# Reordering of the K/Q block evacuations around layer 1's attention, self-ordering waits on ScalarE, and a rework of the MoE overflow path

A Trainium2 kernel in raw Bass, reviewed for correctness before it was run.

## The reference

~~~python
import math
import jax, jax.numpy as jnp
from jax import lax
import numpy as np
D_MODEL = 1024
BATCH = 1
SEQ = 256
DEPTH = 2
N_A_LAYERS = DEPTH // 2
N_B_LAYERS = DEPTH - N_A_LAYERS
HGRN_HEADS = 8
HGRN_DK = D_MODEL // HGRN_HEADS
HGRN_DV = D_MODEL // HGRN_HEADS
HGRN_CHUNK = 64
DIFF_HEADS = 8
DIFF_DH = D_MODEL // (2 * DIFF_HEADS)
DIFF_DV = 2 * DIFF_DH
Q_BLOCK = 128
N_EXPERTS = 16
N_GROUPS = 4
EXPERTS_PER_GROUP = N_EXPERTS // N_GROUPS
TOP_K = 2
D_EXPERT = 512
MOE_BLOCK = 128
DEEPNORM_ALPHA = (2.0 * DEPTH) ** 0.25
DEEPNORM_BETA = (8.0 * DEPTH) ** -0.25
LN_EPS = 1e-5
RMS_EPS = 1e-6
kernel_name = "yoco_hgrn2_diffattn_grouped_moe"
def layer_norm(x, g, b):
    xf = x.astype(jnp.float32)
    mu = jnp.mean(xf, axis=-1, keepdims=True)
    var = jnp.mean(jnp.square(xf - mu), axis=-1, keepdims=True)
    return ((xf - mu) * lax.rsqrt(var + LN_EPS) * g + b).astype(x.dtype)
def rms_norm(xf, g):
    return xf * lax.rsqrt(jnp.mean(jnp.square(xf), axis=-1, keepdims=True) + RMS_EPS) * g
def hgrn2_mixer(x, w_in, lb, norm_g, w_out):
    B, S, _ = x.shape
    H, DK, DV, C = HGRN_HEADS, HGRN_DK, HGRN_DV, HGRN_CHUNK
    f32 = jnp.float32
    proj = jnp.einsum('bsd,de->bse', x, w_in)
    q, fl, v, g = jnp.split(proj, 4, axis=-1)
    f = lb + (1.0 - lb) * jax.nn.sigmoid(fl.astype(f32))
    log_f = jnp.log(f)
    k = 1.0 - f
    def to_chunks(t):
        return t.astype(f32).reshape(B, S // C, C, H, t.shape[-1] // H).transpose(1, 0, 3, 2, 4)
    causal = jnp.tril(jnp.ones((C, C), dtype=bool))
    def step(state, inp):
        qc, kc, vc, lfc = inp
        b = jnp.cumsum(lfc, axis=2)
        ref = b[:, :, C // 2 - 1:C // 2, :]
        scores = jnp.einsum('bhtd,bhsd->bhts', qc * jnp.exp(b - ref), kc * jnp.exp(ref - b))
        scores = jnp.where(causal, scores, 0.0)
        o = (jnp.einsum('bhts,bhsv->bhtv', scores, vc)
             + jnp.einsum('bhtd,bhdv->bhtv', qc * jnp.exp(b), state))
        b_last = b[:, :, -1:, :]
        new_state = (jnp.exp(b_last)[:, :, 0, :, None] * state
                     + jnp.einsum('bhsd,bhsv->bhdv', kc * jnp.exp(b_last - b), vc))
        return new_state, o
    state0 = jnp.zeros((B, H, DK, DV), f32)
    _, o = lax.scan(step, state0, (to_chunks(q), to_chunks(k), to_chunks(v), to_chunks(log_f)))
    o = o.transpose(1, 0, 3, 2, 4).reshape(B, S, H, DV)
    o = rms_norm(o, norm_g).reshape(B, S, H * DV) * jax.nn.sigmoid(g.astype(f32))
    return jnp.einsum('bse,ed->bsd', o.astype(x.dtype), w_out)
def shared_kv(x, kv_w):
    B, S, _ = x.shape
    kv = jnp.einsum('bsd,de->bse', x, kv_w)
    kpart, vpart = jnp.split(kv, [2 * DIFF_HEADS * DIFF_DH], axis=-1)
    k = kpart.reshape(B, S, DIFF_HEADS, 2, DIFF_DH).transpose(0, 2, 3, 1, 4)
    v = vpart.reshape(B, S, DIFF_HEADS, DIFF_DV).transpose(0, 2, 1, 3)
    return k, v
def diff_attention(x, k, v, w_q, lam, subln_g, w_out, lambda_init):
    B, S, _ = x.shape
    H, DH, DV = DIFF_HEADS, DIFF_DH, DIFF_DV
    NB = S // Q_BLOCK
    q = jnp.einsum('bsd,de->bse', x, w_q).reshape(B, S, H, 2, DH).transpose(0, 2, 3, 1, 4)
    q = q * (DH ** -0.5)
    lamf = lam.astype(jnp.float32)
    lam_val = (jnp.exp(jnp.sum(lamf[0] * lamf[1])) - jnp.exp(jnp.sum(lamf[2] * lamf[3]))
               + lambda_init)
    q_blocks = q.reshape(B, H, 2, NB, Q_BLOCK, DH).transpose(3, 0, 1, 2, 4, 5)
    kpos = jnp.arange(S)
    def attend(inp):
        qb, bi = inp
        qpos = bi * Q_BLOCK + jnp.arange(Q_BLOCK)
        s = jnp.einsum('bhcqd,bhckd->bhcqk', qb, k).astype(jnp.float32)
        s = jnp.where(kpos[None, :] <= qpos[:, None], s, -jnp.inf)
        p = jax.nn.softmax(s, axis=-1)
        a = p[:, :, 0] - lam_val * p[:, :, 1]
        return jnp.einsum('bhqk,bhkv->bhqv', a.astype(v.dtype), v)
    o = lax.map(attend, (q_blocks, jnp.arange(NB)))
    o = o.transpose(1, 0, 3, 2, 4).reshape(B, S, H, DV).astype(jnp.float32)
    o = rms_norm(o, subln_g) * (1.0 - lambda_init)
    return jnp.einsum('bse,ed->bsd', o.reshape(B, S, H * DV).astype(x.dtype), w_out)
def moe_ffn(x, router_w, router_b, w_gate, w_up, w_down):
    B, S, D = x.shape
    NB = S // MOE_BLOCK
    xb = x.reshape(B, NB, MOE_BLOCK, D).transpose(1, 0, 2, 3).reshape(NB, B * MOE_BLOCK, D)
    expert_group = jnp.arange(N_EXPERTS) // EXPERTS_PER_GROUP
    def block(xt):
        probs = jax.nn.softmax((xt @ router_w).astype(jnp.float32), axis=-1)
        sel = probs + router_b
        gscore = lax.top_k(sel.reshape(-1, N_GROUPS, EXPERTS_PER_GROUP), TOP_K)[0].sum(-1)
        gbest = jnp.argmax(gscore, axis=-1)
        in_group = expert_group[None, :] == gbest[:, None]
        _, idx = lax.top_k(jnp.where(in_group, sel, -jnp.inf), TOP_K)
        gates = jnp.take_along_axis(probs, idx, axis=-1)
        gates = gates / jnp.sum(gates, axis=-1, keepdims=True)
        comb = jnp.sum(jax.nn.one_hot(idx, N_EXPERTS, dtype=jnp.float32) * gates[..., None], axis=1)
        h = (jax.nn.silu(jnp.einsum('td,edf->tef', xt, w_gate))
             * jnp.einsum('td,edf->tef', xt, w_up))
        h = h * comb[:, :, None].astype(h.dtype)
        return jnp.einsum('tef,efd->td', h, w_down)
    y = lax.map(block, xb)
    return y.reshape(NB, B, MOE_BLOCK, D).transpose(1, 0, 2, 3).reshape(B, S, D)
def setup_inputs(seed: int = 0) -> dict:
    key = jax.random.key(seed)
    ks = jax.random.split(key, 20)
    D = D_MODEL
    nrm = jax.random.normal
    f32 = jnp.float32
    d_a = HGRN_HEADS * HGRN_DK
    d_bq = 2 * DIFF_HEADS * DIFF_DH
    d_bv = DIFF_HEADS * DIFF_DV
    return {
        "x": nrm(ks[0], (BATCH, SEQ, D), f32),
        "a_w_in": nrm(ks[1], (N_A_LAYERS, D, 4 * d_a), f32) * D ** -0.5,
        "a_lb": nrm(ks[2], (N_A_LAYERS + 1, d_a), f32) * 0.1,
        "a_norm_g": 1.0 + 0.02 * nrm(ks[3], (N_A_LAYERS, HGRN_HEADS, HGRN_DV), f32),
        "a_w_out": nrm(ks[4], (N_A_LAYERS, d_a, D), f32) * d_a ** -0.5 * DEEPNORM_BETA,
        "kv_w": nrm(ks[5], (D, d_bq + d_bv), f32) * D ** -0.5,
        "b_w_q": nrm(ks[6], (N_B_LAYERS, D, d_bq), f32) * D ** -0.5,
        "b_lam": nrm(ks[7], (N_B_LAYERS, 4, DIFF_DH), f32) * 0.1,
        "b_subln_g": 1.0 + 0.02 * nrm(ks[8], (N_B_LAYERS, DIFF_DV), f32),
        "b_w_out": nrm(ks[9], (N_B_LAYERS, d_bv, D), f32) * d_bv ** -0.5 * DEEPNORM_BETA,
        "ln1_g": 1.0 + 0.02 * nrm(ks[10], (DEPTH, D), f32),
        "ln1_b": 0.02 * nrm(ks[11], (DEPTH, D), f32),
        "ln2_g": 1.0 + 0.02 * nrm(ks[12], (DEPTH, D), f32),
        "ln2_b": 0.02 * nrm(ks[13], (DEPTH, D), f32),
        "router_w": nrm(ks[14], (D, N_EXPERTS), f32) * D ** -0.5,
        "router_b": 0.01 * nrm(ks[15], (N_EXPERTS,), f32),
        "moe_w_gate": nrm(ks[16], (DEPTH, N_EXPERTS, D, D_EXPERT), f32) * D ** -0.5,
        "moe_w_up": nrm(ks[17], (DEPTH, N_EXPERTS, D, D_EXPERT), f32) * D ** -0.5,
        "moe_w_down": nrm(ks[18], (DEPTH, N_EXPERTS, D_EXPERT, D), f32) * D_EXPERT ** -0.5 * DEEPNORM_BETA,
    }
def reference(x, a_w_in, a_lb, a_norm_g, a_w_out, kv_w, b_w_q, b_lam, b_subln_g, b_w_out,
              ln1_g, ln1_b, ln2_g, ln2_b, router_w, router_b, moe_w_gate, moe_w_up, moe_w_down):
    lb_all = jnp.cumsum(jax.nn.softmax(a_lb.astype(jnp.float32), axis=0), axis=0)
    k_sh, v_sh = None, None
    for l in range(DEPTH):
        if l < N_A_LAYERS:
            mix = hgrn2_mixer(x, a_w_in[l], lb_all[l], a_norm_g[l], a_w_out[l])
        else:
            if l == N_A_LAYERS:
                k_sh, v_sh = shared_kv(x, kv_w)
            j = l - N_A_LAYERS
            lambda_init = 0.8 - 0.6 * math.exp(-0.3 * l)
            mix = diff_attention(x, k_sh, v_sh, b_w_q[j], b_lam[j], b_subln_g[j], b_w_out[j],
                                 lambda_init)
        x = layer_norm(DEEPNORM_ALPHA * x + mix, ln1_g[l], ln1_b[l])
        ffn = moe_ffn(x, router_w, router_b, moe_w_gate[l], moe_w_up[l], moe_w_down[l])
        x = layer_norm(DEEPNORM_ALPHA * x + ffn, ln2_g[l], ln2_b[l])
    return x
_drawn_inputs = setup_inputs
def setup_inputs(seed=0):
    import zlib
    import numpy as np
    out = dict(_drawn_inputs(seed))
    spreads = {}
    factors = {'a_norm_g': 4.729, 'b_subln_g': 5.101}
    for name, (base, spread) in spreads.items():
        noise = np.random.default_rng([zlib.crc32(name.encode()), seed]).standard_normal(out[name].shape)
        drawn = base * np.exp(spread * noise) if base else spread * noise
        out[name] = __import__('jax').numpy.asarray(drawn.astype(out[name].dtype))
    for name, factor in factors.items():
        out[name] = (out[name] * factor).astype(out[name].dtype)
    return out
~~~

## The kernel before

This version deadlocked:

~~~text
DeadlockException: Deadlock detected!
simulate(): machine quiescent with 65 timeline(s) still parked — deadlock:
  core 0 I-1364: parked on SemWait { wait: SyncWait { sync_type: semaphore, id: 120, ant_name: Some("proj_ready"), wait_mode: sem_ge_imm, wait_value: Some(28), wait_reg: None }, receive_overhead_ns: 7 }
  core 0 I-1366: parked on DeviceAcquire { device: Engine { engine: DVE, component: WAIT_STAGE }, role: OTHER, parts: DeviceParts { mask: 65535, mode: 0 } }
  core 0 I-1368: parked on DeviceAcquire { device: Engine { engine: DVE, component: WAIT_STAGE }, role: OTHER, parts: DeviceParts { mask: 65535, mode: 0 } }
  core 0 I-1369: parked on DeviceAcquire { device: Engine { engine: DVE, component: WAIT_STAGE }, role: OTHER, parts: DeviceParts { mask: 65535, mode: 0 } }
  core 0 I-1371: parked on DeviceAcquire { device: Engine { engine: DVE, component: WAIT_STAGE }, role: OTHER, parts: DeviceParts { mask: 65535, mode: 0 } }
  core 0 I-1373: parked on DeviceAcquire { device: Engine { engine: DVE, component: WAIT_STAGE }, role: OTHER, parts: DeviceParts { mask: 65535, mode: 0 } }
  core 0 I-1375: parked on DeviceAcquire { device: Engine { engine: DVE, component: WAIT_STAGE }, role: OTHER, parts: DeviceParts { mask: 65535, mode: 0 } }
  core 0 I-1376: parked on DeviceAcquire { device: Engine { engine: DVE, component: WAIT_STAGE }, role: OTHER, parts: DeviceParts { mask: 65535, mode: 0 } }
[cut]
~~~

Parts that the change does not touch are left out, as marked.

~~~python
import math
from contextlib import ExitStack
import concourse.bass as bass
from concourse import mybir
F32 = mybir.dt.float32
BF16 = mybir.dt.bfloat16
I32 = mybir.dt.int32
ALU = mybir.AluOpType
ACT = mybir.ActivationFunctionType
AX = mybir.AxisListType
P = 128
D = 1024
T = 256
TT = T // P
KT = D // P
LAYERS = 2
HEADS = 8
CHUNK = 64
DH = 64
E = 16
GROUPS = 4
F = 512
FT = F // P
SLOTS = 64
PAIRS = E // 2
COLS = 512
ALPHA = (2.0 * LAYERS) ** 0.25
LAMBDA_INIT = 0.8 - 0.6 * math.exp(-0.3 * 1)
LN_EPS = 1e-5
RMS_EPS = 1e-6
BIG = 1e30
SCALE = DH ** -0.5
RING = 2
(V0, V1, HP0, HP1, HP2, HP3, G0, G1, AO0, AO1,
 K0, Q0, K1, Q1, BV0, BV1, BO0, BO1) = range(18)
HP = [HP0, HP1, HP2, HP3]
XT_BANK, GU_BANK, YT_BANK, YS_BANK = 4, 5, 6, 7
def build(nc, ins, out):
    ctx = ExitStack()
    with ctx:
        def sb(name, shape, dt=F32):
            return ctx.enter_context(nc.sbuf_tensor(name, shape, dt))
        def sem(name):
            return ctx.enter_context(nc.semaphore(name))
# ... lines 45 to 125 left out
        ps = ctx.enter_context(nc.psum_tensor("ps", [P, 8, COLS], F32))
# ... lines 127 to 232 left out
        def _(sp):
# ... lines 234 to 255 left out
            wg, wu, wd = ins["moe_w_gate"], ins["moe_w_up"], ins["moe_w_down"]
            def load_expert(layer, e, which, index):
                pick_e = (lambda w: w[layer, bass.ds(index, 1)].rearrange("one (k p) n -> p (one k) n", p=P))
                if which == 0:
# ... lines 260 to 297 left out
        def _(pool):
# ... lines 299 to 303 left out
            step(pool.memset(ones[:, :], 1.0))
            pool.affine_select(out=ident[:, :], in_=ones[:, :], compare_op=ALU.is_equal, fill=0.0,
                               base=0, pattern=[[-1, P]], channel_multiplier=1).then_inc(consts_ready, 1)
            pool.affine_select(out=later[:, :], in_=ones[:, :], compare_op=ALU.is_gt, fill=0.0,
# ... lines 308 to 323 left out
            step(pool.memset(slot[:, :, :], -1.0))
            step(pool.memset(gate[:, :, :], 0.0))
            pool.memset(scm, 0.0).then_inc(consts_ready, 1)
            for hp in range(4):
                pool.wait_ge(ex_ready, hp + 1)
                pool.wait_ge(kk_ready, hp + 1)
                if hp:
                    pool.wait_ge(kbt_ps, hp)
                pool.tensor_tensor(ke, kk, e2, ALU.mult).then_inc(pool_step, 1)
                pool.tensor_tensor(kb, kk, e4, ALU.mult).then_inc(pool_step, 1)
                steps[0] += 2
                pool.wait_ge(pool_step, steps[0])
                for h in range(2):
                    at = h * T
                    pool.tensor_scalar(kbs[:, h, 0:CHUNK], kb[:, at:at + CHUNK],
                                       e3[:, at + 2 * CHUNK - 1:at + 2 * CHUNK], None, ALU.mult)
                    last = pool.tensor_copy(kbs[:, h, CHUNK:P], kb[:, at + CHUNK:at + P])
                last.then_inc(k_ready, 1)
            def overflow(e, count, i, done):
                with pool.If(count > 1):
                    with pool.Fori(1, count, 1):
                        pool.wait_ge(op_ready, done)
                        pool.wait_ge(slots_ready, layer + 1)
                        pool.tensor_tensor(o_pick_g, o_pick, gate[:, :, bass.ds(2 * i + e, 1)].to_broadcast([P, TT, SLOTS]),
                                           ALU.mult).then_inc(opg_ready, 1)
                        pool.reg_add(done, done, 1)
            done = pool.alloc_register("pool_done")
            pool.reg_mov(done, 1)
            for layer in range(LAYERS):
                pool.wait_ge(slots_ready, layer + 1)
                if layer:
                    pool.wait_ge(put_ps, (PAIRS + 1) * layer)
                pool.memset(pick_g[:, :, :, :], 0.0).then_inc(pickg_ready, 1)
                with pool.Fori(0, PAIRS, 1) as i:
                    count_a = pool.value_load(chunks[0:1, bass.ds(2 * i, 1)], min_val=0, max_val=T // SLOTS)
                    count_b = pool.value_load(chunks[0:1, bass.ds(2 * i + 1, 1)], min_val=0, max_val=T // SLOTS)
                    overflow(0, count_a, i, done)
                    pool.wait_ge(put_ps, (PAIRS + 1) * layer + i + 1)
                    pool.wait_ge(pick_ready, (2 * PAIRS + 2) * layer + 2 * i + 2)
                    pool.wait_ge(slots_ready, layer + 1)
                    for e in range(2):
                        last = pool.tensor_tensor(pick_g[:, :, e, :], pick_ab[e],
                                                  gate[:, :, bass.ds(2 * i + e, 1)].to_broadcast([P, TT, SLOTS]),
                                                  ALU.mult)
                    last.then_inc(pickg_ready, 1)
                    overflow(1, count_b, i, done)
        @block.scalar
        def _(act):
            def load_ln(i):
                layer, which = divmod(i, 2)
                for j, name in enumerate(("g", "b")):
                    row = ins[f"ln{which + 1}_{name}"][layer:layer + 1, :]
                    act.dma_start(ln_gb[:, j, :], row.broadcast_to([P, D])).then_inc(ln_in, 16)
            act.dma_start(prow[0:16, :], ins["a_lb"].rearrange("l (h d) -> (l h) d", d=P)).then_inc(small_in, 16)
            act.dma_start(prow[16:24, :], ins["a_norm_g"][0]).then_inc(small_in, 16)
            act.dma_start(prow[24:25, :], ins["b_subln_g"]).then_inc(small_in, 16)
            act.dma_start(lam_in[:, :, :].rearrange("p a d -> p (a d)"),
                           ins["b_lam"].rearrange("l a d -> l (a d)").broadcast_to([P, 4 * DH])).then_inc(small_in, 16)
            act.dma_start(router[:, :, :], ins["router_w"].rearrange("(k p) e -> p k e", p=P)).then_inc(router_in, 16)
            act.dma_start(router_bias[:, :], ins["router_b"].rearrange("(a e) -> a e", a=1)
                           .broadcast_to([P, E])).then_inc(router_in, 16)
# ... lines 385 to 389 left out
            def transposed(call, scale=None):
                for i, bank in enumerate((0, 2)):
                    act.wait_ge(tp_ready, 4 * call + bank + 1)
                    if scale is None:
                        nc.scalar.activation(xT[:, 2 * bank:2 * bank + 2, :].rearrange("p k t -> p (k t)"),
                                             ps[:, bank, :], ACT.Copy).then_inc(xT_act, 1)
                    else:
                        for j in range(2):
                            last = nc.scalar.activation(xT[:, 2 * bank + j, :], ps[:, bank, j * T:(j + 1) * T],
                                                        ACT.Identity, scale=scale(2 * bank + j))
                        last.then_inc(xT_act, 1)
            def take(n, j, dst, sem_done, func=ACT.Copy):
                act.wait_ge(proj_ready, 2 * n + j + 1)
                nc.scalar.activation(dst, ps[:, 4 + 2 * (n % 2) + j, :], func).then_inc(sem_done, 1)
            def heads_out(k):
                act.wait_ge(o_ps, k + 1)
                hp = k % 4
                bank = 3 if k < 4 else 2 + k % 2
                junk = f if k < 4 else mix[:, 6, :]
                src = ps[:, bank, :].rearrange("p (h t d) -> p h t d", h=2, t=TT)
                for h in range(2):
                    for t in range(TT):
                        at = 2 * hp + h
                        nc.scalar.activation(junk[:, (2 * h + t) * P:(2 * h + t + 1) * P], src[:, h, t, :], ACT.Square,
                                             accum_out=ss[:, t * HEADS + at:t * HEADS + at + 1])
                last = nc.scalar.activation(o[:, :, 2 * hp * P:(2 * hp + 2) * P].rearrange("p t (h d) -> p h t d", h=2),
                                            src, ACT.Copy)
                last.then_inc(o_ready, 1)
            def root(i, width):
                act.wait_ge(var_ready, i + 1)
                nc.scalar.activation(rs[:, 1, 0:width], rs[:, 0, 0:width], ACT.Sqrt).then_inc(root_ready, 1)
# ... lines 421 to 426 left out
            for n in (V0, V1):
                take(n, 0, v[:, 0, n * COLS:(n + 1) * COLS], v_act)
            for hp in range(4):
                take(HP[hp], 0, sg, sg_ready, ACT.Sigmoid)
                act.wait_ge(f_ready, hp + 1)
                nc.scalar.activation(lf, f, ACT.Ln).then_inc(lf_ready, 1)
# ... lines 433 to 443 left out
                nc.scalar.activation(kbT[:, :, :].rearrange("p h d -> p (h d)"), ps[:, 1, 0:2 * P],
                                     ACT.Copy).then_inc(kbt_ready, 1)
            for i, n in enumerate((G0, G1)):
                for j in range(2):
                    take(n, j, g[:, j, i * COLS:(i + 1) * COLS], g_ready, ACT.Sigmoid)
# ... lines 449 to 451 left out
            def moe(layer):
                def overflow(count, done):
                    with act.If(count > 1):
                        with act.Fori(1, count, 1):
                            act.wait_ge(oxe_ps, done)
                            nc.scalar.activation(o_xe[:, :, :].rearrange("p k s -> p (k s)"), ps[:, XT_BANK, :],
                                                 ACT.Copy).then_inc(oxe_ready, 1)
                            act.wait_ge(ogu_ps, done)
                            nc.scalar.activation(silu[:, :], ps[:, GU_BANK, 0:FT * SLOTS],
                                                 ACT.Silu).then_inc(osilu_ready, 1)
                            act.reg_add(done, done, 1)
                def take_xe(e, value):
                    act.wait_ge(xe_ps, value)
                    nc.scalar.activation(xe[e].rearrange("p k s -> p (k s)"), ps[:, XT_BANK, :],
                                         ACT.Copy).then_inc(xe_ready, 1)
                g0 = (2 * PAIRS + 1) * layer
                act.wait_ge(slots_ready, layer + 1)
                take_xe(0, g0 + 1)
                with act.Fori(0, PAIRS, 1) as i:
                    count_a = act.value_load(chunks[0:1, bass.ds(2 * i, 1)], min_val=0, max_val=T // SLOTS)
                    count_b = act.value_load(chunks[0:1, bass.ds(2 * i + 1, 1)], min_val=0, max_val=T // SLOTS)
                    for e, count in enumerate((count_a, count_b)):
                        overflow(count, done)
                        act.wait_ge(gu_ps, 2 * (PAIRS * layer + i) + 1 + e)
                        nc.scalar.activation(silu[:, :], ps[:, GU_BANK, 0:FT * SLOTS],
                                             ACT.Silu).then_inc(silu_ready, 1)
                        take_xe(1 - e, g0 + 2 * i + 2 + e)
            def router_exp(layer):
                act.wait_ge(logit_ready, layer + 1)
                nc.scalar.activation(rt[:, 1, :], rt[:, 0, :], ACT.Exp).then_inc(rexp_ready, 1)
            done = act.alloc_register("act_done")
            act.reg_mov(done, 1)
            root(next(roots), TT)
            transposed(2)
            reload_ln(1)
            router_exp(0)
            moe(0)
            root(next(roots), TT)
            transposed(3)
            reload_ln(2)
            for i, n in enumerate((K0, Q0, K1, Q1)):
                dst = (kT, qT)[i % 2]
                take(n, 0, dst[:, 4 * (i // 2):4 * (i // 2) + 2, :].rearrange("p h t -> p (h t)"), kq_act)
            def probabilities(h):
                u = h % 2
                act.wait_ge(s_ready, h + 1)
                if h >= 2:
                    act.wait_ge(a_ready, h - 1)
                for c in range(2):
                    for qt, (lo, hi) in enumerate(((0, P), (P, 3 * P))):
                        at = 2 * qt + c
                        last = nc.scalar.activation(s_ex[:, u, c, lo:hi], s_in[:, u, c, lo:hi], ACT.Exp,
                                                    bias=amx[:, u, at:at + 1], scale=SCALE,
                                                    accum_out=asum[:, u, at:at + 1])
                last.then_inc(p_ready, 1)
            for h in range(4):
                probabilities(h)
            take(BV0, 0, v[:, 0, 0:COLS], v_act)
            for h in range(4, 6):
                probabilities(h)
            take(BV1, 0, v[:, 0, COLS:D], v_act)
            for h in range(6, 8):
                probabilities(h)
            for hp in range(4):
                for h in (2 * hp, 2 * hp + 1):
                    act.wait_ge(at_ps, h + 1)
                    nc.scalar.activation(aT[:, h % 2, 0:3, :].rearrange("p s n -> p (s n)"), ps[:, h % 2, 0:3 * P],
                                         ACT.Copy).then_inc(at_ready, 1)
                if hp:
                    heads_out(4 + hp - 1)
            heads_out(7)
            root(next(roots), 2 * HEADS)
            transposed(4, lambda k: pcol[:, 24:25])
            root(next(roots), TT)
            transposed(5)
            reload_ln(3)
            router_exp(1)
            moe(1)
            root(next(roots), TT)
        @block.vector
        def _(dve):
            V = nc.vector
# ... lines 534 to 538 left out
            def transposed(call, scale=None):
                for bank in (1, 3):
                    dve.wait_ge(tp_ready, 4 * call + bank + 1)
                    if scale is None:
                        V.tensor_copy(xT[:, 2 * bank:2 * bank + 2, :].rearrange("p k t -> p (k t)"),
                                      ps[:, bank, :]).then_inc(xT_dve, 1)
                    else:
                        for j in range(2):
                            last = V.tensor_scalar(xT[:, 2 * bank + j, :], ps[:, bank, j * T:(j + 1) * T],
                                                   scale(2 * bank + j), None, ALU.mult)
                        last.then_inc(xT_dve, 1)
            def take(n, j, dst, sem_done):
                dve.wait_ge(proj_ready, 2 * n + j + 1)
                V.tensor_copy(dst, ps[:, 4 + 2 * (n % 2) + j, :]).then_inc(sem_done, 1)
            def rstd(i, width):
                dve.wait_ge(root_ready, i + 1)
# ... lines 555 to 656 left out
            def rms(call, pairs):
                dve.wait_ge(o_ready, pairs)
                V.tensor_scalar(rs[:, 0, :], ss[:, :], 1.0 / P, RMS_EPS, ALU.mult, ALU.add).then_inc(var_ready, 1)
                step(rstd(call, 2 * HEADS))
# ... lines 661 to 675 left out
            def route(layer):
                N = TT * E
# ... lines 678 to 700 left out
                NG = TT * GROUPS
# ... lines 702 to 714 left out
                pick_first(tg(gs), GROUPS, first_g[:, :], (m2, tg(rg[:, 9, 0:NG]), tg(rg[:, 10, 0:NG])), tg(ohg))
                g4 = ohg.unsqueeze(2).to_broadcast([P, NG, 4])
                pen = rg[:, 11, 0:NG]
                V.tensor_scalar(pen, ohg, BIG, -BIG, ALU.mult, ALU.add)
                step(V.tensor_tensor(tmp_a.rearrange("p (g e) -> p g e", e=4),
                                     sel.rearrange("p (g e) -> p g e", e=4), g4, ALU.mult))
                step(V.tensor_tensor(selm.rearrange("p (g e) -> p g e", e=4), tmp_a.rearrange("p (g e) -> p g e", e=4),
                                     pen.unsqueeze(2).to_broadcast([P, NG, 4]), ALU.add))
                pick_first(te(selm), E, first_e[:, :], (m2, te(tmp_a), te(tmp_b)), te(oh1))
                step(V.scalar_tensor_tensor(selm, oh1, -BIG, selm, ALU.mult, ALU.add))
# ... lines 725 to 729 left out
                step(V.reciprocal(rg[:, 1, 0:TT], m2))
                V.tensor_tensor(gate[:, :, 0:E], te(pm), rg[:, 1, 0:TT].unsqueeze(2).to_broadcast([P, TT, E]), ALU.mult)
                dve.wait_ge(rank_ps, layer + 1)
                step(V.scalar_tensor_tensor(tmp_a, ps[:, GU_BANK, 0:N], 1.0, both, ALU.add, ALU.mult))
# ... lines 734 to 736 left out
                for c in range(2, T // SLOTS):
                    step(V.tensor_scalar(count_f[0:1, 2, :], count_f[0:1, 0, :], float(c * SLOTS), None, ALU.is_gt))
                    step(V.tensor_tensor(count_f[0:1, 1, :], count_f[0:1, 1, :], count_f[0:1, 2, :], ALU.add))
                V.tensor_scalar(chunks[:, :], count_f[0:1, 1, :], 1.0, None, ALU.add).then_inc(slots_ready, 1)
                dve.wait_ge(slots_ready, layer + 1)
            def moe(layer):
                def pick_expert(e, index):
                    V.tensor_tensor(pick_ab[e], iota[:, 0:SLOTS].unsqueeze(1).to_broadcast([P, TT, SLOTS]),
                                    slot[:, :, bass.ds(index, 1)].to_broadcast([P, TT, SLOTS]),
                                    ALU.is_equal).then_inc(pick_ready, 1)
                def overflow(count, done, index):
                    with dve.If(count > 1):
                        with dve.Fori(1, count, 1) as c:
                            dve.wait_ge(o_free, done)
                            V.tensor_tensor(o_pick, iota[:, bass.ds(SLOTS * c, SLOTS)].unsqueeze(1)
                                            .to_broadcast([P, TT, SLOTS]),
                                            slot[:, :, bass.ds(index, 1)].to_broadcast([P, TT, SLOTS]),
                                            ALU.is_equal).then_inc(op_ready, 1)
                            dve.wait_ge(osilu_ready, done)
                            V.tensor_tensor(o_hT[:, :], ps[:, GU_BANK, FT * SLOTS:2 * FT * SLOTS], silu[:, :],
                                            ALU.mult).then_inc(oh_done, 1)
                            dve.wait_ge(oput_ps, done)
                            V.tensor_copy(o_put[:, :], ps[0:SLOTS, XT_BANK, 0:T]).then_inc(oput_done, 1)
                            dve.wait_ge(oyt_ps, done)
                            V.tensor_copy(o_yT[:, :, :].rearrange("p k s -> p (k s)"), ps[:, YT_BANK, :]
                                          ).then_inc(oyt_done, 1)
                            dve.wait_ge(oys_ps, done)
                            V.tensor_copy(o_ys[:, 0:COLS], ps[0:SLOTS, YS_BANK, :])
                            V.tensor_copy(o_ys[:, COLS:D], ps[0:SLOTS, GU_BANK, :]).then_inc(oys_done, 1)
                            dve.reg_add(done, done, 1)
                def combine(index):
                    dve.wait_ge(ys_ps, 2 * index + 1)
                    V.tensor_copy(ys[:, 0:COLS], ps[:, YS_BANK, :]).then_inc(ys_done, 1)
                    dve.wait_ge(put_ps, index + 1)
                    V.tensor_copy(put[:, :], ps[:, YT_BANK, 0:T]).then_inc(put_done, 1)
                    dve.wait_ge(ys_ps, 2 * index + 2)
                    V.tensor_copy(ys[:, COLS:D], ps[:, YS_BANK, :]).then_inc(ys_done, 1)
                V.memset(yT[:, :, :, :], 0.0).then_inc(yt_done, 1)
                V.memset(hT[:, :, :], 0.0).then_inc(h_done, 1)
                for e in range(2):
                    pick_expert(e, e)
                with dve.Fori(0, PAIRS, 1) as i:
                    count_a = dve.value_load(chunks[0:1, bass.ds(2 * i, 1)], min_val=0, max_val=T // SLOTS)
                    count_b = dve.value_load(chunks[0:1, bass.ds(2 * i + 1, 1)], min_val=0, max_val=T // SLOTS)
                    for e, count in enumerate((count_a, count_b)):
                        overflow(count, done, 2 * i + e)
                        n = 2 * (PAIRS * layer + i) + 1 + e
                        dve.wait_ge(silu_ready, n)
# ... lines 785 to 792 left out
                                      ).then_inc(yt_done, 1)
                combine((PAIRS + 1) * layer + PAIRS)
                dve.wait_ge(acc_ps, (PAIRS + 1) * (layer + 1))
                for t in range(TT):
                    for j in range(2):
                        cols = x[:, t, j * COLS:(j + 1) * COLS]
                        last = V.scalar_tensor_tensor(cols, cols, ALPHA, ps[:, 2 * t + j, :], ALU.mult, ALU.add)
                step(last)
            done = dve.alloc_register("dve_done")
            dve.reg_mov(done, 1)
            dve.wait_ge(router_in, 32)
            route(0)
            moe(0)
            layer_norm()
            transposed(3)
            for i, n in enumerate((K0, Q0, K1, Q1)):
                dst = (kT, qT)[i % 2]
                take(n, 1, dst[:, 4 * (i // 2) + 2:4 * (i // 2) + 4, :].rearrange("p h t -> p (h t)"), kq_dve)
            def masked_scores(h):
                u = h % 2
                dve.wait_ge(s_ps, h + 1)
                if h >= 2:
                    dve.wait_ge(p_ready, h - 1)
                V.tensor_tensor(s_in[:, u, :, 0:3 * P], ps[:, 2 * u:2 * u + 2, 0:3 * P],
                                amask[:, :].unsqueeze(1).to_broadcast([P, 2, 3 * P]), ALU.add).then_inc(s_ready_raw, 1)
                dve.wait_ge(s_ready_raw, h + 1)
                V.reduce_max(amx[:, u, 0:2], s_in[:, u, :, 0:P], axis=AX.X)
                step(V.reduce_max(amx[:, u, 2:4], s_in[:, u, :, P:3 * P], axis=AX.X))
                V.tensor_scalar(amx[:, u, :], amx[:, u, :], -SCALE, None, ALU.mult).then_inc(s_ready, 1)
            def weights(h):
                u = h % 2
                dve.wait_ge(p_ready, h + 1)
                step(V.reciprocal(arec[:, u, :], asum[:, u, :]))
                r = arec[:, u, :].rearrange("p (t c) -> p t c", c=2)
                step(V.tensor_scalar(r[:, :, 1:2], r[:, :, 1:2], lam[:, 4:5], None, ALU.mult))
                spans = ((0, 1), (1, 3))
                def tiles(c, lo, hi):
                    return s_ex[:, u, c, lo * P:hi * P].rearrange("p (s n) -> p s n", n=P)
                a = o3[:, :, h * P:(h + 1) * P]
                for t, (lo, hi) in enumerate(spans):
                    last = V.tensor_scalar(a[:, lo:hi, :], tiles(0, lo, hi), arec[:, u, 2 * t:2 * t + 1],
                                           None, ALU.mult)
                step(last)
                for t, (lo, hi) in enumerate(spans):
                    last = V.scalar_tensor_tensor(a[:, lo:hi, :], tiles(1, lo, hi), arec[:, u, 2 * t + 1:2 * t + 2],
                                                  a[:, lo:hi, :], ALU.mult, ALU.add)
                last.then_inc(a_ready, 1)
            masked_scores(0)
            for h in range(1, HEADS):
                masked_scores(h)
                weights(h - 1)
                if h == 4:
                    take(BV0, 1, v[:, 1, 0:COLS], v_dve)
                if h == 6:
                    take(BV1, 1, v[:, 1, COLS:D], v_dve)
            weights(HEADS - 1)
            rms(next(roots), 8)
            for t in range(TT):
                oh, r = by_head(t)
                V.tensor_tensor(oh, oh, r, ALU.mult).then_inc(o_done[t], 1)
            transposed(4, lambda k: pcol[:, 24:25])
            residual_projection(BO0)
            residual_projection(BO1)
            dve.wait_ge(res_done, 8)
            layer_norm()
            transposed(5)
            route(1)
            moe(1)
            layer_norm()
        @block.tensor
        def _(pe):
            mm = nc.tensor.matmul
            def transposes(call, src):
                for t in range(TT):
                    for k in range(KT):
                        at = (k % 2) * T + t * P
                        last = nc.tensor.transpose(ps[:, k // 2, at:at + P], src[:, t, k * P:(k + 1) * P], ident[:, :])
                        if t == 1 and k % 2:
                            last.then_inc(tp_ready, 1)
# ... lines 872 to 879 left out
            def free(n, j):
                if (n - 2, j) in taken and n not in (K0, Q0):
                    pe.wait_ge(*taken[n - 2, j])
            def arrive(n):
                pe.wait_ge(dense_in[n % RING], 32 * dense_use(n))
            def rows(n, j):
                free(n, j)
                for k in range(KT):
                    last = mm(ps[:, 4 + 2 * (n % 2) + j, :], xT[:, k, j * P:(j + 1) * P], dense[:, n % RING, k, :],
                              start=k == 0, stop=k == KT - 1)
                last.then_inc(proj_ready, 1)
# ... lines 891 to 899 left out
            pe.wait_ge(small_in, 64)
            nc.tensor.transpose(ps[:, 7, 0:25], prow[:, :], ident[0:25, 0:25]).then_inc(pcol_ready, 1)
            pe.wait_ge(x_in, 32)
            for _ in transposes(0, x):
# ... lines 904 to 922 left out
            def states(hp):
                pe.wait_ge(kbt_ready, hp + 1)
                if hp == 0:
                    pe.wait_ge(v_act, 2)
                    pe.wait_ge(v_dve, 2)
                else:
                    pe.wait_ge(st_ready, hp)
# ... lines 930 to 933 left out
            def outputs(hp):
                pe.wait_ge(scm_ready, hp + 1)
                pe.wait_ge(st_ready, hp + 1)
                if hp:
                    pe.wait_ge(o_ready, hp)
                for h in range(2):
                    head = (2 * hp + h) * P
# ... lines 941 to 970 left out
            def moe(layer):
# ... lines 972 to 982 left out
                N = TT * E
# ... lines 984 to 986 left out
                mm(ps[:, GU_BANK, N:N + E], ones[:, :], both[:, 0:E], start=True, stop=False)
                mm(ps[:, GU_BANK, N:N + E], ones[:, :], both[:, E:N], start=False, stop=True).then_inc(rank_ps, 1)
                def gather(onehot):
                    for k in range(KT):
                        for t in range(TT):
                            last = mm(ps[:, XT_BANK, k * SLOTS:(k + 1) * SLOTS], x[:, t, k * P:(k + 1) * P],
                                      onehot[:, t, :], start=t == 0, stop=t == TT - 1)
                    return last
                def gate_up(e, tokens):
                    for w, base in ((w_gate, 0), (w_up, FT)):
                        for j in range(FT):
                            at = (base + j) * SLOTS
                            for k in range(KT):
                                last = mm(ps[:, GU_BANK, at:at + SLOTS], w[:, e, k, j * P:(j + 1) * P],
                                          tokens[:, k, :], start=k == 0, stop=k == KT - 1)
                    return last
                def down(e, h):
                    for k in range(KT):
                        for j in range(FT):
                            last = mm(ps[:, YT_BANK, k * SLOTS:(k + 1) * SLOTS], w_down[:, e, j, k * P:(k + 1) * P],
                                      h[:, j * SLOTS:(j + 1) * SLOTS], start=j == 0, stop=j == FT - 1)
                    return last
                def add_up(matrix, rows_):
                    for t in range(TT):
                        for j in range(2):
                            last = mm(ps[:, 2 * t + j, :], matrix[:, t * P:(t + 1) * P], rows_[:, j * COLS:(j + 1) * COLS],
                                      start=False, stop=True, skip_group_check=True)
                    return last
                def overflow(e, count, pair, done):
                    with pe.If(count > 1):
                        with pe.Fori(1, count, 1):
                            g1 = (2 * PAIRS + 1) * layer
                            pe.wait_ge(xe_ready, g1 + 2 * i + 1 + e)
                            pe.wait_ge(op_ready, done)
                            gather(o_pick).then_inc(oxe_ps, 1)
                            pe.wait_ge(gate_in[e], 16 * pair + 16)
                            pe.wait_ge(up_in[e], 16 * pair + 16)
                            pe.wait_ge(h_done, g1 + 2 * i + 1 + e)
                            pe.wait_ge(oxe_ready, done)
                            gate_up(e, o_xe).then_inc(ogu_ps, 1)
                            pe.wait_ge(opg_ready, done)
                            pe.wait_ge(consts_ready, 1)
                            for t in range(TT):
                                last = nc.tensor.transpose(ps[0:SLOTS, XT_BANK, t * P:(t + 1) * P], o_pick_g[:, t, :],
                                                           ident[:, :])
                            last.then_inc(oput_ps, 1)
                            pe.wait_ge(down_in[e], 16 * pair + 16)
                            pe.wait_ge(yt_done, g1 + 2 * i + 1 + e)
                            pe.wait_ge(oh_done, done)
                            down(e, o_hT).then_inc(oyt_ps, 1)
                            pe.wait_ge(oyt_done, done)
                            if e:
                                pe.wait_ge(ys_done, 2 * ((PAIRS + 1) * layer + i) + 2)
                            for k in range(KT):
                                bank = (YS_BANK, GU_BANK)[k // 4]
                                last = nc.tensor.transpose(ps[0:SLOTS, bank, (k % 4) * P:(k % 4 + 1) * P], o_yT[:, k, :],
                                                           ident[:, :])
                            last.then_inc(oys_ps, 1)
                            pe.wait_ge(oput_done, done)
                            pe.wait_ge(oys_done, done)
                            add_up(o_put, o_ys).then_inc(o_free, 1)
                            pe.reg_add(done, done, 1)
                def turn(index, half):
                    for k in range(4):
                        last = nc.tensor.transpose(ps[:, YS_BANK, k * P:(k + 1) * P],
                                                   yT[:, 4 * half + k, :, :].rearrange("p e s -> p (e s)"), ident[:, :])
                    last.then_inc(ys_ps, 1)
                def turn_picks():
                    for t in range(TT):
                        last = nc.tensor.transpose(ps[:, YT_BANK, t * P:(t + 1) * P],
                                                   pick_g[:, t, :, :].rearrange("p e s -> p (e s)"), ident[:, :])
                    last.then_inc(put_ps, 1)
                g0 = (2 * PAIRS + 1) * layer
                c0 = (PAIRS + 1) * layer
                k0 = (2 * PAIRS + 2) * layer
                pe.wait_ge(slots_ready, layer + 1)
                pe.wait_ge(pick_ready, k0 + 1)
                gather(pick_ab[0]).then_inc(xe_ps, 1)
                with pe.Fori(0, PAIRS, 1) as i:
                    count_a = pe.value_load(chunks[0:1, bass.ds(2 * i, 1)], min_val=0, max_val=T // SLOTS)
                    count_b = pe.value_load(chunks[0:1, bass.ds(2 * i + 1, 1)], min_val=0, max_val=T // SLOTS)
                    pair = PAIRS * layer + i
                    overflow(0, count_a, pair, done)
                    pe.wait_ge(gate_in[0], 16 * pair + 16)
                    pe.wait_ge(up_in[0], 16 * pair + 16)
# ... lines 1072 to 1134 left out
            columns(K1, 0)
            pe.wait_ge(kq_act, 2)
            pe.wait_ge(kq_dve, 2)
            attention_scores(0)
            attention_scores(1)
# ... lines 1140 to 1142 left out
            rows(BV0, 0)
            pe.wait_ge(kq_act, 4)
            pe.wait_ge(kq_dve, 4)
            attention_scores(4)
            rows(BV0, 1)
            attention_scores(5)
            block_of(BV1, rows, (6, 7))
            pe.wait_ge(v_act, 4)
            pe.wait_ge(v_dve, 4)
            def attention_turn(h):
                pe.wait_ge(a_ready, h + 1)
                if h == 0:
                    pe.wait_ge(s_ready_raw, HEADS)
                if h >= 2:
                    pe.wait_ge(at_ready, h - 1)
# ... lines 1158 to 1161 left out
            def attention_out(h):
                hp, u = divmod(h, 2)
                pe.wait_ge(at_ready, h + 1)
                if hp >= 2 and u == 0:
                    pe.wait_ge(o_ready, 4 + hp - 1)
                bank = 2 + hp % 2
                cols = slice(h * P, (h + 1) * P)
# ... lines 1169 to 1186 left out
def kernel(**inputs):
# ... lines 1188 to 1193 left out
    for name, a in inputs.items():
        a = _np.ascontiguousarray(a)
        arrays[f"in_{name}"] = a
        aps[name] = nc.dram_tensor(f"in_{name}", a.shape, _mybir.dt.from_np(a.dtype), kind="ExternalInput").ap()
    out = nc.dram_tensor("out", (1, T, D), _mybir.dt.float32, kind="ExternalOutput").ap()
# ... lines 1199 to 1202 left out
~~~

## The change

The change sets the order in which ScalarE and VectorE take the K1 and Q1 projection blocks to match the order in which TensorE produces them between attention scores, so that score evacuation and projection advance together. ScalarE gets two waits on its own semaphores before it reuses scratch memory. In the MoE overflow path the gated one-hot is now built on VectorE beside `o_pick`, which frees GpSimd of the count registers and conditionals. The two half-width transposes there become plain matmuls against the identity.

~~~diff
--- before.py
+++ after.py
@@ -338,36 +338,22 @@
                     pool.tensor_scalar(kbs[:, h, 0:CHUNK], kb[:, at:at + CHUNK],
                                        e3[:, at + 2 * CHUNK - 1:at + 2 * CHUNK], None, ALU.mult)
                     last = pool.tensor_copy(kbs[:, h, CHUNK:P], kb[:, at + CHUNK:at + P])
                 last.then_inc(k_ready, 1)
-            def overflow(e, count, i, done):
-                with pool.If(count > 1):
-                    with pool.Fori(1, count, 1):
-                        pool.wait_ge(op_ready, done)
-                        pool.wait_ge(slots_ready, layer + 1)
-                        pool.tensor_tensor(o_pick_g, o_pick, gate[:, :, bass.ds(2 * i + e, 1)].to_broadcast([P, TT, SLOTS]),
-                                           ALU.mult).then_inc(opg_ready, 1)
-                        pool.reg_add(done, done, 1)
-            done = pool.alloc_register("pool_done")
-            pool.reg_mov(done, 1)
             for layer in range(LAYERS):
                 pool.wait_ge(slots_ready, layer + 1)
                 if layer:
                     pool.wait_ge(put_ps, (PAIRS + 1) * layer)
                 pool.memset(pick_g[:, :, :, :], 0.0).then_inc(pickg_ready, 1)
                 with pool.Fori(0, PAIRS, 1) as i:
-                    count_a = pool.value_load(chunks[0:1, bass.ds(2 * i, 1)], min_val=0, max_val=T // SLOTS)
-                    count_b = pool.value_load(chunks[0:1, bass.ds(2 * i + 1, 1)], min_val=0, max_val=T // SLOTS)
-                    overflow(0, count_a, i, done)
                     pool.wait_ge(put_ps, (PAIRS + 1) * layer + i + 1)
                     pool.wait_ge(pick_ready, (2 * PAIRS + 2) * layer + 2 * i + 2)
                     pool.wait_ge(slots_ready, layer + 1)
                     for e in range(2):
                         last = pool.tensor_tensor(pick_g[:, :, e, :], pick_ab[e],
                                                   gate[:, :, bass.ds(2 * i + e, 1)].to_broadcast([P, TT, SLOTS]),
                                                   ALU.mult)
                     last.then_inc(pickg_ready, 1)
-                    overflow(1, count_b, i, done)
         @block.scalar
         def _(act):
             def load_ln(i):
                 layer, which = divmod(i, 2)
@@ -401,8 +387,10 @@
             def take(n, j, dst, sem_done, func=ACT.Copy):
                 act.wait_ge(proj_ready, 2 * n + j + 1)
                 nc.scalar.activation(dst, ps[:, 4 + 2 * (n % 2) + j, :], func).then_inc(sem_done, 1)
             def heads_out(k):
+                if k > 4:
+                    act.wait_ge(o_ready, k)
                 act.wait_ge(o_ps, k + 1)
                 hp = k % 4
                 bank = 3 if k < 4 else 2 + k % 2
                 junk = f if k < 4 else mix[:, 6, :]
@@ -488,11 +476,11 @@
             moe(0)
             root(next(roots), TT)
             transposed(3)
             reload_ln(2)
-            for i, n in enumerate((K0, Q0, K1, Q1)):
+            def take_kq(i):
                 dst = (kT, qT)[i % 2]
-                take(n, 0, dst[:, 4 * (i // 2):4 * (i // 2) + 2, :].rearrange("p h t -> p (h t)"), kq_act)
+                take((K0, Q0, K1, Q1)[i], 0, dst[:, 4 * (i // 2):4 * (i // 2) + 2, :].rearrange("p h t -> p (h t)"), kq_act)
             def probabilities(h):
                 u = h % 2
                 act.wait_ge(s_ready, h + 1)
                 if h >= 2:
@@ -503,16 +491,21 @@
                         last = nc.scalar.activation(s_ex[:, u, c, lo:hi], s_in[:, u, c, lo:hi], ACT.Exp,
                                                     bias=amx[:, u, at:at + 1], scale=SCALE,
                                                     accum_out=asum[:, u, at:at + 1])
                 last.then_inc(p_ready, 1)
-            for h in range(4):
+            for i in range(3):
+                take_kq(i)
+            probabilities(0)
+            take_kq(3)
+            for h in range(1, 4):
                 probabilities(h)
             take(BV0, 0, v[:, 0, 0:COLS], v_act)
             for h in range(4, 6):
                 probabilities(h)
             take(BV1, 0, v[:, 0, COLS:D], v_act)
             for h in range(6, 8):
                 probabilities(h)
+            act.wait_ge(p_ready, HEADS)
             for hp in range(4):
                 for h in (2 * hp, 2 * hp + 1):
                     act.wait_ge(at_ps, h + 1)
                     nc.scalar.activation(aT[:, h % 2, 0:3, :].rearrange("p s n -> p (s n)"), ps[:, h % 2, 0:3 * P],
@@ -751,8 +744,11 @@
                             V.tensor_tensor(o_pick, iota[:, bass.ds(SLOTS * c, SLOTS)].unsqueeze(1)
                                             .to_broadcast([P, TT, SLOTS]),
                                             slot[:, :, bass.ds(index, 1)].to_broadcast([P, TT, SLOTS]),
                                             ALU.is_equal).then_inc(op_ready, 1)
+                            dve.wait_ge(op_ready, done)
+                            V.tensor_tensor(o_pick_g, o_pick, gate[:, :, bass.ds(index, 1)].to_broadcast([P, TT, SLOTS]),
+                                            ALU.mult).then_inc(opg_ready, 1)
                             dve.wait_ge(osilu_ready, done)
                             V.tensor_tensor(o_hT[:, :], ps[:, GU_BANK, FT * SLOTS:2 * FT * SLOTS], silu[:, :],
                                             ALU.mult).then_inc(oh_done, 1)
                             dve.wait_ge(oput_ps, done)
@@ -804,11 +800,12 @@
             route(0)
             moe(0)
             layer_norm()
             transposed(3)
-            for i, n in enumerate((K0, Q0, K1, Q1)):
+            def take_kq(i):
                 dst = (kT, qT)[i % 2]
-                take(n, 1, dst[:, 4 * (i // 2) + 2:4 * (i // 2) + 4, :].rearrange("p h t -> p (h t)"), kq_dve)
+                take((K0, Q0, K1, Q1)[i], 1, dst[:, 4 * (i // 2) + 2:4 * (i // 2) + 4, :].rearrange("p h t -> p (h t)"),
+                     kq_dve)
             def masked_scores(h):
                 u = h % 2
                 dve.wait_ge(s_ps, h + 1)
                 if h >= 2:
@@ -836,16 +833,22 @@
                 for t, (lo, hi) in enumerate(spans):
                     last = V.scalar_tensor_tensor(a[:, lo:hi, :], tiles(1, lo, hi), arec[:, u, 2 * t + 1:2 * t + 2],
                                                   a[:, lo:hi, :], ALU.mult, ALU.add)
                 last.then_inc(a_ready, 1)
+            take_kq(0)
+            take_kq(1)
             masked_scores(0)
             for h in range(1, HEADS):
                 masked_scores(h)
+                if h == 1:
+                    take_kq(2)
+                if h == 6:
+                    take(BV1, 1, v[:, 1, COLS:D], v_dve)
                 weights(h - 1)
+                if h == 2:
+                    take_kq(3)
                 if h == 4:
                     take(BV0, 1, v[:, 1, 0:COLS], v_dve)
-                if h == 6:
-                    take(BV1, 1, v[:, 1, COLS:D], v_dve)
             weights(HEADS - 1)
             rms(next(roots), 8)
             for t in range(TT):
                 oh, r = by_head(t)
@@ -1026,10 +1029,10 @@
                             gate_up(e, o_xe).then_inc(ogu_ps, 1)
                             pe.wait_ge(opg_ready, done)
                             pe.wait_ge(consts_ready, 1)
                             for t in range(TT):
-                                last = nc.tensor.transpose(ps[0:SLOTS, XT_BANK, t * P:(t + 1) * P], o_pick_g[:, t, :],
-                                                           ident[:, :])
+                                last = mm(ps[0:SLOTS, XT_BANK, t * P:(t + 1) * P], o_pick_g[:, t, :], ident[:, :],
+                                          start=True, stop=True)
                             last.then_inc(oput_ps, 1)
                             pe.wait_ge(down_in[e], 16 * pair + 16)
                             pe.wait_ge(yt_done, g1 + 2 * i + 1 + e)
                             pe.wait_ge(oh_done, done)
@@ -1038,10 +1041,10 @@
                             if e:
                                 pe.wait_ge(ys_done, 2 * ((PAIRS + 1) * layer + i) + 2)
                             for k in range(KT):
                                 bank = (YS_BANK, GU_BANK)[k // 4]
-                                last = nc.tensor.transpose(ps[0:SLOTS, bank, (k % 4) * P:(k % 4 + 1) * P], o_yT[:, k, :],
-                                                           ident[:, :])
+                                last = mm(ps[0:SLOTS, bank, (k % 4) * P:(k % 4 + 1) * P], o_yT[:, k, :], ident[:, :],
+                                          start=True, stop=True)
                             last.then_inc(oys_ps, 1)
                             pe.wait_ge(oput_done, done)
                             pe.wait_ge(oys_done, done)
                             add_up(o_put, o_ys).then_inc(o_free, 1)
~~~

## The check

The check is the build for the chip, then a run in the instruction-level simulator with its race detector on. The run must end, and the outputs must be finite and agree with the reference within bounds. The ways it can end:

A. it passes
B. a data race: two accesses to the same memory (SBUF, PSUM or DRAM) that nothing orders, a PSUM bank conflict among them
C. a semaphore race: a wait that different increments can meet, or an increment or clear that is not ordered with a wait and can change what the wait sees
D. deadlock or hang: instructions wait on each other for ever, whether the build finds the cycle, the simulator stops, or the run times out
E. NaN or inf turns up in an output or on the way
F. wrong values: finite, but they differ from the reference by more than the check allows
G. a read of memory that was never written or still holds another tile's data, or an access out of bounds
H. the build refuses the kernel: no space, an operand or instruction that the hardware rules do not allow, or a check of the builder such as low-precision accumulation
I. the chip stops the program with an error

## The review, before the run

**Attention order (highest risk).** The old stall was VectorE at `proj_ready >= 28`, which is Q1 (n=13), j=1. It stood ahead of `masked_scores(0)`, while PE evidently needed a score bank drained first. Three PE lines after `attention_scores(1)` are hidden. The counts imply K1 j1, then Q1 interleaved with scores 2 and 3.

New trace, assuming score h waits for `s_ready_raw >= h-1`:
- VectorE takes K0 and Q0, which meets PE's `kq_dve, 2`. It then runs scores 0 and 1 and takes K1 j1 (26), which PE issues after score 1.
- `weights(0)` needs `p_ready` 1. ScalarE takes K0, Q0, K1 j0 (25, issued before score 0), then runs `probabilities(0)`.
- `masked_scores(2)` needs `s_ps` 3 and `p_ready` 1. `weights(1)` needs `p_ready` 2, which sits behind ScalarE's Q1 j0 (27). PE reaches that with `s_ready_raw` at most 1.
- VectorE then takes Q1 j1 (28). PE needs `s_ready_raw` of at most 2 there, already given.
- BV0 j0 needs K1 j0 taken. `kq_act, 4` and `kq_dve, 4` are both met before score 4. VectorE takes BV0 j1 (30) after `weights(3)`, and PE issues it after score 4, which needs `masked_scores(2)`.
- BV1 j1 (32) is taken after `masked_scores(6)`. PE needs `s_ready_raw` of 5 or 6, given by heads 4 and 5.

No cycle appears, whichever of projection and score comes first inside `block_of`.

**Banks.** Projections use 4–7 and scores use 0–3. `free` holds a bank until its block two earlier has been taken, and the counts 1 to 4 of `kq_act` and `kq_dve` keep their meaning. The late takes write tiles 4–7 of `kT` and `qT`, while heads 0–3 read tiles 0–3. `kq_* >= 4` guards head 4.

**Score buffers.** `s_in` and `amx` are reused behind `p_ready >= h-1`. `s_ex` and `asum` are reused behind `a_ready >= h-1`. Both hold with the new order.

**ScalarE self-waits.** `act.wait_ge(o_ready, k)` for k=5..7 needs exactly the k earlier `heads_out` calls, so it can be met. It orders rewrites of `mix[:, 6, :]`. `act.wait_ge(p_ready, HEADS)` needs 8, and all eight `probabilities` calls precede it. `p_ready` 8 also implies `s_ready` 8, hence VectorE's reductions over `s_in` are complete. That suffices if `aT` and the scratch lie over `s_in`. It would not suffice over `s_ex`, which `weights(7)` may still be reading. The aliasing lines are hidden.

**Overflow.** `o_pick` increments `op_ready`, `dve.wait_ge(op_ready, done)` orders the read, and `o_pick_g` increments `opg_ready` once per trip. PE waits for the same `done`. Reuse is guarded by `o_free`, after PE has read both. The first trip waits for `o_free >= 1`, so an initial credit must exist in hidden code. `gate` was written earlier on VectorE, before the `slots_ready` wait. GpSimd loses only waits and reads, and nothing else consumes its removed register.

**Matmul for transpose.** The stationary operand is [128, 64] and the moving identity is [128, 128], giving [64, 128], the same result. Each has `start=True, stop=True` on disjoint columns. By the Trainium skill's PSUM page a start clears status bits, not data, over the bank. No accumulation group is open in XT, YS or GU at that point, and the accumulators sit in banks 0–3. `oxe_ready` and `oh_done` order the earlier readers.

**Numerics.** Max subtraction is per row and per component. No row is wholly masked. Multiplying by the identity adds only zeros to each element.

**Least trust.** The aliasing of `aT` and `mix[:, 6, :]` with the score buffers deserves the least trust, then the code after attention, which the deadlocked run did not reach. The self-waits have exactly the counts needed for reuse of the `s_in` memory, which speaks for that layout.

A 0.62, B 0.14, C 0.04, D 0.07, E 0.02, F 0.06, G 0.02, H 0.02, I 0.01

Forecast: A

## The result

The version passed the check.

## Why

**The stall and where it stood.** In the earlier run VectorE was parked on `proj_ready` 28. By `dve.wait_ge(proj_ready, 2 * n + j + 1)` that is n=13 (Q1), j=1. The waiter stands in VectorE's loop over K0, Q0, K1, Q1, ahead of `masked_scores(0)`.

On TensorE, `columns(K1, 0)` brings the count to 25 and `rows(BV0, 0)` brings it to 29. Counts 26 to 28 therefore fall between them, evidently in the left-out lines after `attention_scores(1)`.

VectorE had already passed 24 and 26 in code order, so K1 was not the obstacle. Scores alternate banks 0–1 and 2–3 (`ps[:, 2 * u:2 * u + 2, 0:3 * P]`), so score 2 needs the bank that `masked_scores(0)` empties. That TensorE reaches score 2 before the second half of Q1 is inferred; the two runs fit it.

**What holds now.** `take_kq(3)` on VectorE follows `masked_scores(0)`, `(1)` and `(2)`, so the first three scores have been read before it waits for 28. `weights(1)` before it needs `p_ready` 2. That sits behind ScalarE's wait for 27, which TensorE can meet from scores already drained.

The place has a lower limit too. TensorE has `pe.wait_ge(kq_dve, 4)` before `attention_scores(4)`. If `take_kq(3)` stood after `masked_scores(4)`, VectorE would wait for score 4 while TensorE waited for the take (not run). ScalarE has the same limit through `kq_act` and `probabilities(4)`.

**Buffers in attention.** Blocks K1 and Q1 fill tiles 4–7 of `kT` and `qT`, while heads 0–3 use tiles 0–3, so late takes do not touch operands in use. `s_in` is rewritten only after `dve.wait_ge(p_ready, h - 1)`, and `s_ex` only after `act.wait_ge(a_ready, h - 1)`.

**ScalarE's waits on itself.** Before `heads_out(k)` there have been k earlier calls, each adding one to `o_ready`, so `act.wait_ge(o_ready, k)` can be met. `act.wait_ge(p_ready, HEADS)` asks for 8 after eight calls of `probabilities`. One more in either would have stopped ScalarE for ever (not run).

**Overflow.** VectorE now writes `o_pick` and waits for `op_ready` at `done`. It then writes `o_pick_g` and adds one to `opg_ready`, once per trip, as TensorE expects. `dve.wait_ge(o_free, done)` guards the reuse of both tiles, because each trip raises `o_free` on `add_up`, after TensorE's last read of them in that trip. Without the wait on `op_ready`, the read of `o_pick` would follow its write with only engine order between them.

**Matmul in place of transpose.** A [128, 64] stationary operand against `ident` gives [64, 128], as before. The starts fall in banks 4, 5 and 7. The running sums of `add_up` (`start=False`) are in banks 0–3, whose status bits these starts do not clear. A start in those banks would have replaced part of the sum or made a later `add_up` overwrite part of it (not run).

**What stays open.** No output shows that any expert had more than 64 tokens, so the pass may never have entered the overflow branch. The first trip needs an `o_free` credit from left-out code. No run with the new order of the K1 and Q1 takes leaves out the two ScalarE waits or the move of `take(BV1, 1, ...)`; the earlier run had none of the three but stopped before it could reach them. Whether those changes were needed is therefore not shown.

## On a chip

The pass covers one set of inputs in the simulator and shows nothing of a chip run. The Trainium skill's PSUM page says that two engines in the same bank and quadrant at once raise an error there and can corrupt data, so the chip depends on the same semaphore order, in which the race detector found no conflict on the path that ran. The overflow branch depends on routing counts, and nothing shown says it was entered.

## The review in hindsight

The forecast was right. The deciding step was reading 28 as Q1, j=1 and then walking VectorE, ScalarE and TensorE together through scores 2 to 7 with `s_ready_raw`, `p_ready` and `proj_ready` values. It allowed either order of projection and score inside `block_of`, so that left-out order did not decide the trace, although the trace still assumed which `s_ready_raw` count score h waits for.

It left one piece of evidence unused. VectorE had passed 26 before it stopped, which shows that its take of K1 was not what stopped it.

One sentence is inaccurate: "GpSimd loses only waits and reads". GpSimd also lost the write of `o_pick_g` and the only increments of `opg_ready`; the review does count their replacement on VectorE.

The inference that an initial `o_free` credit "must exist" holds only if an overflow trip runs, and the pass does not show that one did.

## What to carry to other kernels

When one engine evacuates both projections and scores, compare its order of waits with the producer's order of increments. For each take, find the earliest and the latest place that closes no cycle: here the Q1 take deadlocked before `masked_scores(0)` and passed after `masked_scores(2)`. The last wait that was met is as useful as the one that stuck, since it bounds where the producer stopped. When work moves to another engine, move its increments too and count them per trip; a pass does not show that a branch runs correctly if the data may not have entered it.
